# A change to a kernel

A Trainium2 kernel in Tile for eight cores. Each change is traced through the code before it is run; then its result is given, and at the end why.

## The inputs

From the reference program:

~~~python
D_MODEL = 1024
BATCH = 1
SEQ = 256
DEPTH = 2
CHUNK = 64
MIX_WIDTH = D_MODEL
RWKV_HEADS = 8
RWKV_HEAD_DIM = 64
RWKV_WIDTH = RWKV_HEADS * RWKV_HEAD_DIM
DECAY_LORA = 64
ICL_LORA = 64
GATE_LORA = 128
RWKV_IN = 3 * RWKV_WIDTH + DECAY_LORA + ICL_LORA + GATE_LORA
RET_HEADS = 4
RET_QK_DIM = 64
RET_V_DIM = 128
RET_QK_WIDTH = RET_HEADS * RET_QK_DIM
RET_V_WIDTH = RET_HEADS * RET_V_DIM
RET_IN = 2 * RET_QK_WIDTH + 2 * RET_V_WIDTH
PROJ_WIDTH = RWKV_IN + RET_IN
D_FF = 2816
ROPE_BASE = 10000.0
NORM_EPS = 1e-6
LN_X_EPS = 64e-5
kernel_name = "hybrid_rwkv7_retnet_macaron_trunk"
_drawn_inputs = setup_float32
def setup_float32(seed: int = 0) -> dict:
    key = jax.random.key(0)
    ks = jax.random.split(key, 32)
    f32 = jnp.float32
    def nrm(k, shape, scale):
        return jax.random.normal(k, shape, f32) * scale
    decay_speed = -7.0 + 5.0 * jnp.linspace(0.0, 1.0, RWKV_WIDTH, dtype=f32) ** 0.85 + 0.5
    return {
        "x": nrm(ks[0], (BATCH, SEQ, D_MODEL), 1.0),
        "ffn1_norm": 1.0 + nrm(ks[1], (DEPTH, D_MODEL), 0.1),
        "ffn1_w_gate": nrm(ks[2], (DEPTH, D_MODEL, D_FF), D_MODEL ** -0.5),
        "ffn1_w_up": nrm(ks[3], (DEPTH, D_MODEL, D_FF), D_MODEL ** -0.5),
        "ffn1_w_down": nrm(ks[4], (DEPTH, D_FF, D_MODEL), D_FF ** -0.5),
        "mix_norm": 1.0 + nrm(ks[5], (DEPTH, D_MODEL), 0.1),
        "w_in": nrm(ks[6], (DEPTH, D_MODEL, PROJ_WIDTH), D_MODEL ** -0.5),
        "shift_mu": jax.random.uniform(ks[7], (DEPTH, RWKV_IN), f32),
        "w0": decay_speed[None, :] + nrm(ks[8], (DEPTH, RWKV_WIDTH), 0.1),
        "w_lora_up": nrm(ks[9], (DEPTH, DECAY_LORA, RWKV_WIDTH), 0.1),
        "a0": nrm(ks[10], (DEPTH, RWKV_WIDTH), 0.1),
        "a_lora_up": nrm(ks[11], (DEPTH, ICL_LORA, RWKV_WIDTH), 0.5 * ICL_LORA ** -0.5),
        "g_lora_up": nrm(ks[12], (DEPTH, GATE_LORA, RWKV_WIDTH), GATE_LORA ** -0.5),
        "k_k": 0.85 + nrm(ks[13], (DEPTH, RWKV_WIDTH), 0.05),
        "k_a": 1.0 + nrm(ks[14], (DEPTH, RWKV_WIDTH), 0.05),
        "r_k": nrm(ks[15], (DEPTH, RWKV_HEADS, RWKV_HEAD_DIM), 0.1),
        "ln_x_w": 1.0 + nrm(ks[16], (DEPTH, RWKV_WIDTH), 0.1),
        "ln_x_b": nrm(ks[17], (DEPTH, RWKV_WIDTH), 0.01),
        "w_out": nrm(ks[18], (DEPTH, MIX_WIDTH, D_MODEL), MIX_WIDTH ** -0.5),
        "ffn2_norm": 1.0 + nrm(ks[19], (DEPTH, D_MODEL), 0.1),
        "ffn2_w_gate": nrm(ks[20], (DEPTH, D_MODEL, D_FF), D_MODEL ** -0.5),
        "ffn2_w_up": nrm(ks[21], (DEPTH, D_MODEL, D_FF), D_MODEL ** -0.5),
        "ffn2_w_down": nrm(ks[22], (DEPTH, D_FF, D_MODEL), D_FF ** -0.5),
        "final_norm": 1.0 + nrm(ks[23], (D_MODEL,), 0.1),
    }
def setup_float32(seed=0):
    import zlib
    import numpy as np
    out = dict(_drawn_inputs(seed))
    spreads = {}
    factors = {'k_k': 3.041, 'ln_x_b': 8.0}
    for name, (base, spread) in spreads.items():
        noise = np.random.default_rng([zlib.crc32(name.encode()), seed]).standard_normal(out[name].shape)
        drawn = base * np.exp(spread * noise) if base else spread * noise
        out[name] = __import__('jax').numpy.asarray(drawn.astype(out[name].dtype))
    for name, factor in factors.items():
        out[name] = (out[name] * factor).astype(out[name].dtype)
    return out
def setup_inputs():
    return {k: jnp.asarray(v).astype(jnp.bfloat16) for k, v in setup_float32(0).items()}
~~~

## The kernel

This version passes the check below. Parts that the changes do not touch are left out, as marked.

~~~python
import math
import numpy as np
import ml_dtypes
import concourse.bass as bass
from concourse import mybir
BF = mybir.dt.bfloat16
F32 = mybir.dt.float32
A = mybir.AluOpType
AF = mybir.ActivationFunctionType
G = [list(range(8))]
AX = ("core_a", "core_b", "hbm")
CDEC = 0.5 * math.exp(-0.5)
def input_shard_spec():
    v = (None, AX)
    return {
        "ffn1_w_gate": (None, None, AX), "ffn1_w_up": (None, None, AX), "ffn1_w_down": (None, None, AX),
        "ffn2_w_gate": (None, None, AX), "ffn2_w_up": (None, None, AX), "ffn2_w_down": (None, None, AX),
        "w_out": (None, None, AX), "mix_norm": v, "ffn2_norm": v, "final_norm": (AX,),
        "w0": v, "a0": v, "k_k": v, "k_a": v, "ln_x_w": v, "ln_x_b": v, "r_k": (None, AX, None),
        "w_lora_up": (None, None, AX), "a_lora_up": (None, None, AX), "g_lora_up": (None, None, AX),
    }
def _consts():
# ... lines 23 to 26 left out
    eye = np.eye(128)
# ... lines 28 to 65 left out
    dec = np.zeros((4, 128, 384))
# ... lines 67 to 76 left out
    dec = dec.astype(np.float32).astype(ml_dtypes.bfloat16)
    return big, off, dec
def kernel(tc, ins, outs):
    nc = tc.nc
    with (
        tc.sbuf_pool(name="sb", bufs=1) as sb,
        tc.sbuf_pool(name="tmp", bufs=1) as tp,
        tc.psum_pool(name="ps", bufs=1) as pp,
        nc.allow_low_precision(reason="bf16 operands, fp32 accumulation"),
        tc.manual_schedule(engines={mybir.EngineType.Activation, mybir.EngineType.PE, mybir.EngineType.DVE,
                                    mybir.EngineType.Pool}),
    ):
        Kern(tc, ins, outs, sb, tp, pp).run()
class Kern:
    def __init__(self, tc, ins, outs, sb, tp, pp):
        self.tc, self.nc, self.ins, self.outs = tc, tc.nc, ins, outs
        self.sb, self.tp, self.pp = sb, tp, pp
    def ps(self, name):
        return self.pp.tile([128, 512], F32, name=name, tag="ps", bufs=4)
    def pl(self, name):
        return self.pp.tile([128, 512], F32, name=name, tag="lw", bufs=4)
    def mm(self, out, lhsT, rhs, start=True, stop=True):
        return self.nc.tensor.matmul(out, lhsT=lhsT, rhs=rhs, start=start, stop=stop, skip_group_check=True)
    def act(self, out, in_, f, **kw):
        return self.nc.scalar.activation(out, in_, f, **kw)
    def tt(self, out, a, b, op=A.mult):
        return self.nc.vector.tensor_tensor(out, a, b, op=op)
    def ts(self, out, a, s1, s2=None, op0=A.mult, op1=None):
        if op1 is None:
            return self.nc.vector.tensor_scalar(out, a, s1, None, op0=op0)
        return self.nc.vector.tensor_scalar(out, a, s1, s2, op0=op0, op1=op1)
    def stt(self, out, a, s, b, op0, op1):
        return self.nc.vector.scalar_tensor_tensor(out, a, s, b, op0=op0, op1=op1)
    def run(self):
        nc, sb, ins = self.nc, self.sb, self.ins
        sy, ac, gp = nc.sync, nc.scalar, nc.gpsimd
        big, self.off, dec = _consts()
        cdram = nc.inline_tensor(big, name="cbig")
        ddram = nc.inline_tensor(dec, name="cdec")
        nc.scalar.preload_act_table_set("silu_and_others")
        xin = sb.tile([128, 2, 1024], BF, name="xin", tag="io")
        for h in range(2):
            sy.dma_start(out=xin[:, h, :], in_=ins["x"][0][h * 128:(h + 1) * 128, :])
        self.cst = sb.tile([128, big.shape[1]], BF, name="cst")
        ac.dma_start(out=self.cst[:, 0:128], in_=cdram[:, 0:128])
        g1r = sb.tile([8, 128], BF, name="g1r")
        ac.dma_start(out=g1r[:], in_=ins["ffn1_norm"][0].rearrange("(k p) -> k p", p=128))
        self.lq = []
        wgu0 = self.load_gu(0, 1, step=2)
        self.ld(8, False)
        pid = sy.snap(sy.partition_id())
        self.pid = pid
        xo = sb.tile([128, 2, 128], BF, name="xo")
# ... lines 130 to 135 left out
        pr_ = sb.tile([24, 64], BF, name="prows")
        rows = [ins["w0"][:, :], ins["a0"][:, :], ins["k_k"][:, :], ins["k_a"][:, :], ins["r_k"][:, 0, :],
                ins["ln_x_w"][:, :], ins["ln_x_b"][:, :]]
        sm = []
        gr = sb.tile([7, 128], BF, name="gr")
        sm.append((gr[0:2, :], ins["mix_norm"][:, :]))
        sm.append((gr[2:4, :], ins["ffn2_norm"][:, :]))
        sm.append((gr[4:5, :], ins["ffn1_norm"][1][bass.ds(pid * 128, 128)].unsqueeze(0)))
        sm.append((gr[5:7, :], mu[:, 1664:1792]))
        for i, s in enumerate(rows):
            sm.append((pr_[2 * i:2 * i + 2, :], s))
        for i in range(2):
            sm.append((pr_[14 + 2 * i:16 + 2 * i, :], mu[:, 1536 + 64 * i:1600 + 64 * i]))
        for i, o in enumerate((512, 0, 1024)):
            sm.append((pr_[18 + 2 * i:20 + 2 * i, :], mu[:, bass.ds(o + pid * 64, 64)]))
        lwr = sb.tile([128, 2, 2, 128], BF, name="lwr")
        gp.memset(lwr[:], 0.0)
        for i, n in enumerate(("w_lora_up", "a_lora_up")):
            for h in range(2):
                pr = slice(h * 64, h * 64 + 64)
                sm.append((lwr[pr, :, i, pr], ins[n][:, :, :].rearrange("l k c -> k l c")))
        self.glu = sb.tile([128, 2, 64], BF, name="glu")
        sm.append((self.glu[:], ins["g_lora_up"][:, :, :].rearrange("l k c -> k l c")))
        self.dec = sb.tile([128, 384], BF, name="dec")
        sm.append((self.dec[:], ddram[bass.ds(pid // 2, 1), :, :].rearrange("o p c -> (o p) c")))
        big_ = [(self.cst[:, 128:], cdram[:, 128:])] + [None] * 9
        n = 0
        for bg in big_:
            for o_, i_ in sm[n:n + 3]:
                sy.dma_start(out=o_, in_=i_)
            n += 3
            if bg:
                sy.dma_start(out=bg[0], in_=bg[1])
            else:
                self.ld(1, False)
        self.fing = sb.tile([128, 128], BF, name="fing")
        self.epsn = sb.tile([128, 1], F32, name="epsn")
        gp.memset(self.epsn[:], 1e-6)
        self.epsx = sb.tile([128, 1], F32, name="epsx")
        gp.memset(self.epsx[:], 64e-5)
        self.lnh = sb.tile([128, 1], F32, name="lnh")
        gp.memset(self.lnh[:], math.log(0.5))
        self.ones = sb.tile([128, 128], F32, name="ones")
        gp.memset(self.ones[:], 1.0)
        self.oneb = sb.tile([8, 128], BF, name="oneb")
        gp.memset(self.oneb[:], 1.0)
        self.xg = [sb.tile([128, 8, 258], BF, name=f"xg{i}") for i in range(3)]
        for t in self.xg:
            gp.memset(t[:, :, 0:2], 0.0)
        self.xg = self.xg + self.xg
        self.ssq = {i: sb.tile([8, 514], BF, name=f"ssq{i}") for i in (1, 4)}
        self.sst = {i: [sb.tile([128, 8, 1], F32, name=f"sst{i}{h}") for h in range(2)] for i in (2, 3, 5)}
        self.mhalf = sb.tile([128, 1], F32, name="mhalf")
        gp.memset(self.mhalf[:], -0.5)
        self.deferred = []
        self.s1 = [sb.tile([1, 514], BF, name=f"s1{i}") for i in range(2)]
        for t in self.s1:
            gp.memset(t[:], 0.0)
        self.hb = [[sb.tile([128, 3, 128], BF, name=f"hb{j}{h}") for h in range(2)] for j in range(2)]
        for j in range(2):
            for h in range(2):
                gp.memset(self.hb[j][h][:, 1, :], 0.0)
        self.hall = [[(sb.tile([128, 8, 256], BF, name=f"hall{i}_{h}a"), sb.tile([128, 8, 128], BF, name=f"hall{i}_{h}b"))
                      for h in range(2)] for i in range(2)]
        self.hall = self.hall + self.hall
        self.mxr = [sb.tile([128, 8, 128], BF, name=f"mxr{i}") for i in range(2)]
        self.mxw = [sb.tile([128, 8, 128], BF, name=f"mxw{i}") for i in range(2)]
        self.fin = [sb.tile([128, 8, 65], F32, name=f"fin{h}") for h in range(2)]
# ... lines 204 to 211 left out
        self.xhi = sb.tile([128, 256], BF, name="xhi")
        self.xlo = sb.tile([128, 256], BF, name="xlo")
        gp.memset(self.xlo[:], 0.0)
        self.RB = sb.tile([128, 257], F32, name="RB")
        self.RQ = sb.tile([128, 256], F32, name="RQ")
        self.RT = sb.tile([128, 129], F32, name="RT")
# ... lines 218 to 242 left out
    def prep(self, gr):
        nc, sb = self.nc, self.sb
        eye = self.c("eye")
        p = self.ps("pprm")
        self.mm(p[:, 0:7], gr[:], eye[0:7, 0:7])
        self.gs = sb.tile([128, 7], F32, name="gs")
        self.ts(self.gs[:], p[:, 0:7], 1.0)
        self.mugd = self.gs[:, 5:7]
        for i in (0, 1, 4):
            self.ts(self.gs[:, i:i + 1], self.gs[:, i:i + 1], 0.5)
    def prep2(self, pr_, lwr):
        nc, sb = self.nc, self.sb
        eye = self.c("eye")
# ... lines 256 to 258 left out
        self.vec = v = sb.tile([128, 12, 2], F32, name="vec")
        self.ts(v[:], p2[:, 0:24].rearrange("p (i l) -> p i l", l=2), 1.0)
        self.vd = sb.tile([128, 6, 2], F32, name="vd")
# ... lines 262 to 266 left out
        self.lw = sb.tile([128, 2, 3, 128], BF, name="lw")
        self.brk = sb.tile([128, 2, 128], BF, name="brk")
        self.cen = sb.tile([128, 2, 2, 128], BF, name="cen2")
# ... lines 270 to 277 left out
    def c(self, k):
        a, b = self.off[k]
        return self.cst[:, a:b]
    def chunk(self, gate, out, in_):
        def go(gated):
            if gated and gate is not None:
                self.nc.gpsimd.memset(gate, 0.0)
            self.nc.sync.dma_start(out=out, in_=in_)
        self.lq.append(go)
    def ld(self, n, gated=True):
        for _ in range(min(n, len(self.lq))):
            self.lq.pop(0)(gated)
    def load_gu(self, l, w, step=4):
        t = self.sb.tile([128, 8 * 704 + 64], BF, name=f"wgu{l}{w}", tag="wgu", bufs=2)
        v = t[:, 0:5632].rearrange("p (k c) -> p k c", k=8)
        self.nc.gpsimd.memset(t[:, 5632:], 0.0)
        for k in range(0, 8, step):
            for i, n in enumerate(("gate", "up")):
                src = self.ins[f"ffn{w}_w_{n}"][l].rearrange("(k p) c -> p k c", p=128)
                o = k * 704 + i * 352
                self.chunk(t[0:1, o:o + 1], v[:, k:k + step, i * 352:(i + 1) * 352], src[:, k:k + step, :])
        return t
    def load_wd(self, l, w):
        t = self.sb.tile([128, 8, 3, 128], BF, name=f"wd{l}{w}", tag="wd", bufs=2)
        src = self.ins[f"ffn{w}_w_down"][l].rearrange("(r j) c -> r j c", r=8)
        for r in (0, 4):
            self.chunk(t[0:1, r, 0, 0:1], t[0:117, r:r + 4].rearrange("p r b c -> p r (b c)"),
                       src[r:r + 4, 0:351, :].rearrange("r (p b) c -> p r (b c)", b=3))
        self.chunk(None, t[117:118, :, 0, :], src[:, 351:352, :].rearrange("r o c -> o r c"))
        return t
    def load_win(self, l):
        pid = self.pid
        t = self.sb.tile([128, 8, 768], BF, name=f"win{l}", tag="win", bufs=2)
        src = self.ins["w_in"][l].rearrange("(k p) c -> p k c", p=128)
        hd = pid // 2
        def dm(o, n, s):
            self.chunk(t[0:1, 0, o:o + 1], t[:, :, o:o + n], src[:, :, s])
# ... lines 315 to 323 left out
    def load_wo(self, l):
        w = self.sb.tile([128, 8, 128], BF, name=f"wow{l}", tag="wow", bufs=2)
        r = self.sb.tile([128, 8, 128], BF, name=f"wor{l}", tag="wor", bufs=2)
        src = self.ins["w_out"][l]
        for h in range(2):
            pr = slice(h * 64, h * 64 + 64)
            self.chunk(w[h * 64:h * 64 + 1, 0, 0:1], w[pr], src[0:512, :].rearrange("(r q) d -> q r d", q=64))
            self.chunk(r[h * 64:h * 64 + 1, 0, 0:1], r[pr], src[512:1024, :].rearrange("(r q) d -> q r d", q=64))
        return w, r
    def bcast(self, dst, src, pat):
        cc = self.cc
        sem = cc.sems[self.nsem]
        self.nsem += 1
        inc = cc.remote_dma_broadcast_einops(dst, src, remote_sem=sem, repeat=pat)
        cc.wait_inc(sem, inc, acquire=[dst])
    def startup(self, xin, xo, g1r):
        nc, sb = self.nc, self.sb
        ident = self.c("eye")
        g1f = sb.tile([128, 8], F32, name="g1f")
        wm = sb.tile([128, 256], BF, name="warm")
        nc.vector.memset(wm[:], 0.0)
        pw = self.ps("pwarm")
        for _ in range(16):
            self.mm(pw[:, 0:256], wm[:, 0:128], wm[:])
        self.wm = wm
# ... lines 349 to 351 left out
        junk = sb.tile([128, 1024], BF, name="junk")
        ssqt = sb.tile([128, 2], F32, name="ssqt")
        xg = self.xg[0]
        for h in range(2):
            for j in range(2):
                p = self.pp.tile([128, 512], BF, name="pst", tag="ps", bufs=4)
# ... lines 358 to 371 left out
        for h in range(2):
            m = sb.tile([128, 1], F32, name=f"mean0{h}")
# ... lines 374 to 376 left out
    def own_x(self):
        p = self.pp.tile([128, 256], BF, name="pst", tag="ps", bufs=4)
        for h in range(2):
            self.nc.tensor.transpose(p[:, h * 128:(h + 1) * 128], self.xo[:, h, :], self.c("eye"))
        self.ts(self.xhi[:], p[:], 1.0)
    def norm_R(self, h, m):
        r = self.tp.tile([128, 1], F32, name=f"rst{h}")
        self.nc.gpsimd.tensor_tensor(r[:], m, self.mhalf[:], op=A.pow)
        d = self.tp.tile([128, 128], F32, name=f"dgr{h}")
        self.ts(d[:], self.c("eye"), r[:])
        p = self.ps("psR")
        self.mm(p[:, 0:128], self.ones[:, :], d[:])
        self.act(self.RB[:, 1 + h * 128:129 + h * 128], p[:, 0:128], AF.Copy)
    def sum_m(self, xi, h):
        m = self.tp.tile([128, 1], F32, name=f"msum{h}")
        self.nc.vector.reduce_sum(m[:], self.sst[xi][h][:], axis=mybir.AxisListType.XY)
        return m[:]
    def send_x(self, hs, ps, s, gi, xo):
# ... lines 395 to 397 left out
        for h, p in zip(hs, ps):
            xs = tp.tile([128, 128], BF, name=f"xs{h}")
            self.ts(xs[:], p, self.gs[:, gi:gi + 1])
            self.bcast(self.xg[xo][:, :, 2 + h * 128:130 + h * 128], xs[:], "R p c -> S p R c")
        for h, p in zip(hs, ps):
            sq = tp.tile([128, 128], BF, name=f"sq{h}")
            self.act(sq[:], p, AF.Square, scale=s)
            sqs.append(sq)
        def rest():
            for h, p, sq in zip(hs, ps, sqs):
                q = self.ps("psq")
                if to_ffn:
                    self.mm(q[:, 0:1], sq[:], self.c("onec"))
                    sm = tp.tile([128, 1], F32, name=f"smt{h}")
# ... lines 412 to 426 left out
    def run_deferred(self):
        d, self.deferred = self.deferred, []
        for fn in d:
            fn()
    def ffn(self, fi, wgu, wd, xi, xo, gi, first=False, last=False, prep=None, loads=0):
        nc, tp = self.nc, self.tp
        xg = self.xg[xi]
        MB = (118, 117, 117)
        w = lambda k, b, t: wgu[:, k * 704 + t * 352 + b:k * 704 + t * 352 + b + 382:3]
        def gu(p, b, h, t, k):
            self.mm(p[:, 0:128], w(k, b, t), xg[:, k, 2 + h * 128:130 + h * 128], start=(k == 0), stop=(k == 7))
        R = lambda M, h: self.RB[:M, 1 + h * 128:129 + h * 128]
        def ev1(p, b, h):
            M = MB[b]
            t1 = tp.tile([128, 128], BF, name="t1", bufs=3)
            self.tt(t1[:M], p[:M, 0:128], R(M, h))
            sl = tp.tile([128, 128], BF, name="sil", bufs=3)
            self.act(sl[:M], t1[:M], AF.Silu)
            return sl
        def ev2(p, sl, b, h):
            M = MB[b]
            rs = tp.tile([128, 128], F32, name="rs", bufs=2)
            self.tt(rs[:M], sl[:M], R(M, h))
            hb = self.hb[fi % 2][h]
            self.tt(hb[:M, b, :], p[:M, 0:128], rs[:M])
            if b == 1:
                self.bcast(self.hall[fi][h][0][:118], hb[:118, 0:2, :].rearrange("p b c -> p (b c)"), "R p c -> S p R c")
            elif b == 2:
                self.bcast(self.hall[fi][h][1][:117], hb[:117, 2, :], "R p c -> S p R c")
        PG, PU = [None] * 3, [None] * 3
# ... lines 457 to 483 left out
        GB, UB, SB = [None] * 3, [None] * 3, [None] * 3
        def gB(b):
            GB[b] = self.ps(f"pg{b}")
            for k in range(8):
                gu(GB[b], b, 1, 0, k)
        def uB(b):
            UB[b] = self.pl(f"pu{b}")
            for k in range(8):
                gu(UB[b], b, 1, 1, k)
        gB(0)
        if not first:
            self.norm_R(1, self.sum_m(xi, 1))
        gB(1)
# ... lines 497 to 506 left out
        if prep:
            self.own_x()
            prep()
        if not (fi == 1):
            nc.scalar.preload_act_table_set("natural_log_exp_and_others")
        if last:
            return self.final(fi, wd)
        for h in range(2):
            pd = self.ps(f"pd{h}")
            sl = slice(h * 128, h * 128 + 128)
            if not first:
                self.mm(pd[:, 0:128], self.c("eye2"), self.xhi[:, sl], start=True, stop=False)
                self.mm(pd[:, 0:128], self.c("eye2"), self.xlo[:, sl], start=False, stop=False)
            for b in range(3):
                M = MB[b]
                for r in range(8):
                    self.mm(pd[:, 0:128], wd[:M, r, b, :], self.hsl(fi, h, b, M, r),
                            start=(first and b == 0 and r == 0), stop=(b == 2 and r == 7))
                if h == 1 and b == 0:
                    pend()
                if first and b == 1:
                    self.mm(pd[:, 0:128], self.c("eye2"), self.xhi[:, sl], start=False, stop=False)
            rest = self.send_x([h], [pd[:, 0:128]], 0.5, gi, xo)
            if h == 0:
                pend = rest
            else:
                self.deferred.append(rest)
    def hsl(self, fi, h, b, M, r):
        a, c = self.hall[fi][h]
        return c[:M, r, :] if b == 2 else a[:M, r, b * 128:b * 128 + 128]
    def final(self, fi, wd):
        nc, tp, sb = self.nc, self.tp, self.sb
        for h in range(2):
            pd = self.pl(f"pd{h}")
            payf = sb.tile([128, 65], F32, name=f"pay{h}")
            pay = payf[:].bitcast(BF)
# ... lines 543 to 545 left out
            for b in range(3):
                M = 118 if b == 0 else 117
                for r in range(8):
                    self.mm(pd[:, 0:128], self.hsl(fi, h, b, M, r), wd[:M, r, b, :], start=False,
                            stop=(b == 2 and r == 7))
            self.tt(pay[:, 0:128], pd[:, 0:128], self.fing[:])
            jk = tp.tile([128, 128], BF, name="jk")
            self.act(jk[:], pd[:, 0:128], AF.Square, scale=0.5, accum_out=payf[:, 64:65])
            self.bcast(self.fin[h][:], payf[:], "R p c -> S p R c")
        o = sb.tile([128, 2, 8, 128], BF, name="o", tag="io")
        for h in range(2):
            fv = self.fin[h][:].bitcast(BF)
            st = sb.tile([128, 1], F32, name=f"st{h}")
            nc.vector.reduce_sum(st[:], self.fin[h][:, :, 64:65], axis=mybir.AxisListType.XY)
            l2 = sb.tile([128, 1], F32, name=f"l2{h}")
            self.act(l2[:], st[:], AF.Ln, scale=1.0 / 1024, bias=self.epsn[:])
            rr = sb.tile([128, 1], F32, name=f"rr{h}")
            self.act(rr[:], l2[:], AF.Exp, scale=-0.5, bias=self.lnh[:])
            self.ts(o[:, h, 0:5, :], fv[:, 0:5, 0:128], rr[:])
            self.act(o[:, h, 5:8, :], fv[:, 5:8, 0:128], AF.Copy, scale=rr[:])
            nc.sync.dma_start(out=self.outs[0][0][h * 128:(h + 1) * 128, :],
                              in_=o[:, h].rearrange("p r c -> p (r c)"))
    def fill(self, n):
        while self.fq and n > 0:
            c, fn = self.fq.pop(0)
            fn()
            n -= c
    def mixer(self, l, win, wo, xi, xo, gi):
        nc, tp = self.nc, self.tp
        gp = nc.gpsimd
        xg = self.xg[xi]
        V = lambda i: self.vec[:, i, l:l + 1]
        VD = lambda i: self.vd[:, i, l:l + 1]
        wow, wor = wo
        f = lambda n, sh, dt=BF: tp.tile(sh, dt, name=n)
        HP = [slice(0, 64), slice(64, 128)]
        v2 = lambda t: t[:].rearrange("p (c t) -> p c t", c=2)
        eye64, lev, mg = self.c("eye64"), self.c("lev"), self.c("maskg")
        def proj(p, col, ks):
            for k in ks:
                for h in range(2):
                    self.mm(p[HP[h], 0:129], win[:, k, col:col + 64], xg[:, k, 1 + 128 * h:130 + 128 * h],
                            start=(k == 0), stop=(k == 7))
        def mulR(name, p):
            a = f("sa_" + name, [128, 129])
            self.tt(a[:], p[:, 0:129], self.RT[:])
            return a
        def shift(name, a, mu, eng=None):
            d = f("sd_" + name, [128, 128])
            (eng or nc.vector).tensor_tensor(d[:], a[:, 0:128], a[:, 1:129], op=A.subtract)
            s = f("ss_" + name, [128, 128])
            self.stt(s[:], d[:], mu, a[:, 1:129], A.mult, A.add)
            return s
        gau = f("gau", [128, 257])
        qku = f("qku", [128, 256])
        rv = f("rv", [128, 256])
        pgd = self.ps("pgdA")
        for k in range(8):
            self.mm(pgd[:, 0:129], win[:, k, 128:256], xg[:, k, 1:130], start=(k == 0), stop=(k == 7))
        self.run_deferred()
        self.ld(11 if l == 0 else 4)
        self.act(gau[:, 0:129], pgd[:, 0:129], AF.Copy)
        def retA():
            pqk = self.ps("pqkA")
            for k in range(8):
                self.mm(pqk[:, 0:128], win[:, k, 448:576], xg[:, k, 2:130], start=(k == 0), stop=(k == 7))
            prv = self.ps("prvA")
            for k in range(8):
                self.mm(prv[:, 0:128], xg[:, k, 2:130], win[:, k, 576:704], start=(k == 0), stop=(k == 7))
            self.act(qku[:, 0:128], pqk[:, 0:128], AF.Copy)
            self.act(rv[:, 0:128], prv[:, 0:128], AF.Copy)
        if l == 1:
            retA()
        if self.p2:
            self.p2()
# ... lines 621 to 624 left out
        for j, o in enumerate((0, 257)):
            for h in range(2):
                self.mm(pR[HP[h], 0:129], self.oneb[:, 0:64], q[:, o + 128 * h:o + 129 + 128 * h],
                        start=(j == 0), stop=(j == 1))
        proj(p_wd, 0, range(3, 8))
# ... lines 630 to 634 left out
        proj(p_k, 320, range(8))
        a_wd = mulR("wd", p_wd)
        s_wd = shift("wd", a_wd, V(7))
        tw = f("tw", [128, 128])
        self.act(tw[:], s_wd[:], AF.Tanh)
        for pq_ in HP:
            gp.tensor_copy(self.RB[pq_, 0:129], self.RT[0:64, :])
            gp.tensor_copy(self.RB[pq_, 129:257], self.RT[64:128, 1:129])
        p_ad = self.pl("p_ad")
        proj(p_ad, 64, range(8))
        p_r = self.pl("p_r")
        proj(p_r, 256, range(8))
        pz = self.ps("pz")
        self.mm(pz[:, 0:128], self.lw[:, l, 0, :], tw[:])
        if l == 0:
            retA()
        self.ret_fill(l, win, xg, gau, qku, rv, V, mulR, proj)
        T = self.T
        self.fill(8)
        a_k = mulR("k", p_k)
        s_k = shift("k", a_k, V(9))
        th = f("th", [128, 128], F32)
        self.act(th[:], pz[:, 0:128], AF.Tanh, scale=0.5, bias=VD(0))
        kk = f("kk", [128, 128])
        self.ts(kk[:], s_k[:], V(2))
        a_ad = mulR("ad", p_ad)
        ei = f("ei", [128, 2, 65])
        ksq = f("ksq", [128, 129])
        gp.memset(ei[:, :, 0:1], 1.0)
        gp.memset(ksq[:, 0:1], 0.0)
        gp.tensor_copy(self.RQ[0:64, :], self.RB[0:64, 1:257])
        gp.tensor_tensor(self.RQ[64:128, :], self.RB[64:128, 1:257], self.RB[64:128, 1:257], op=A.mult)
        if l == 0:
            self.ld(4)
        cs = f("cs", [128, 128], F32)
        for c in range(2):
            sl = slice(c * 64, c * 64 + 64)
            nc.vector.tensor_tensor_scan(cs[:, sl], th[:, sl], self.ones[:, 0:64], 0.0, op0=A.add, op1=A.add)
        a_r = mulR("r", p_r)
        d_r = f("sd_r", [128, 128])
        gp.tensor_tensor(d_r[:], a_r[:, 0:128], a_r[:, 1:129], op=A.subtract)
        pa = self.ps("pa")
        self.mm(pa[:, 0:128], self.lw[:, l, 1, :], a_ad[:, 1:129], start=True, stop=False)
        self.mm(pa[:, 0:128], self.lw[:, l, 2, :], a_ad[:, 0:128], start=False, stop=True)
        self.tt(ksq[:, 1:129], kk[:], kk[:])
        self.fill(8)
        pq = self.ps("pq")
        self.mm(pq[:, 0:2], ksq[:, 1:129], self.c("bmc"))
        self.mm(pq[:, 2:4], ksq[:, 0:128], self.c("bmc"))
        en = f("en", [128, 2, 64])
        dcy = f("dcy", [128, 2], F32)
        csv = cs[:].rearrange("p (c t) -> p c t", c=2)
        ta = f("ta", [128, 128])
        self.act(ta[:], pa[:, 0:128], AF.Tanh, scale=0.5, bias=VD(1))
        self.act(ei[:, :, 1:65], csv, AF.Exp, scale=-CDEC)
        self.act(en[:], csv, AF.Exp, scale=CDEC)
        km = f("km", [128, 128])
        self.act(km[:], ta[:], AF.Identity, scale=VD(2), bias=VD(3))
        self.act(dcy[:], csv[:, :, 63], AF.Exp, scale=-CDEC)
        KR = f("KR", [128, 2, 2, 64])
        BK = f("BK", [128, 2, 2, 64])
        b2 = f("b2", [128, 128])
        self.stt(b2[:], ta[:], 1.0, kk[:], A.add, A.mult)
        self.tt(KR[:, 0], v2(kk), ei[:, :, 0:64])
        self.tt(BK[:, 0], v2(b2), en[:])
        lam = f("lam", [128, 4], F32)
        self.ts(lam[:], pq[:, 0:4], -2e-24, op0=A.min)
        nc.vector.reciprocal(lam[:], lam[:])
        self.fill(8)
        PG = [self.ps(f"pgram{h}") for h in range(2)]
        CP = HP
        for h in range(2):
            for c in range(2):
                self.mm(PG[h][CP[c], 0:64], BK[HP[h], 0, c, :], KR[HP[h], 0, c, :])
                self.mm(PG[h][CP[c], 256:320], KR[HP[h], 0, c, :], BK[HP[h], 0, c, :])
        fl = lambda t, i: t[:, i].rearrange("p c t -> p (c t)")
        ptm = self.ps("ptm")
        self.mm(ptm[:, 0:128], fl(BK, 0), self.c("eye"))
        self.mm(ptm[:, 256:384], fl(KR, 0), self.c("eye"))
        ZW = [[None] * 6 for _ in range(2)]
        for h in range(2):
            zw = f(f"ZW{h}0", [128, 128])
            self.stt(zw[:, 0:64], PG[h][:, 256:320], lam[:, 2 + h:3 + h], lev[:, 0:64], A.mult, A.mult)
            self.stt(zw[:, 64:128], PG[h][:, 0:64], lam[:, h:h + 1], mg[:, 0:64], A.mult, A.mult)
            ZW[h][0] = zw
        Zc = lambda h, i, c: ZW[h][i][CP[c], 0:64]
        Wc = lambda h, i, c: ZW[h][i][CP[c], 64:128]
        PTW = [self.pl(f"ptw{h}") for h in range(2)]
        def initT(h):
            for c in range(2):
                self.mm(PTW[h][CP[c], 0:64], Wc(h, 0, c), eye64[CP[c]], start=True, stop=False)
                self.mm(PTW[h][CP[c], 64:128], eye64[CP[c]], Wc(h, 0, c), start=False, stop=False)
        def hopT(i, h):
            n = 128 if i < 4 else 64
            for c in range(2):
                self.mm(PTW[h][CP[c], 0:64], Wc(h, i, c), Zc(h, i, c), start=False, stop=True)
            if i < 4:
                for c in range(2):
                    self.mm(PTW[h][CP[c], 64:128], Zc(h, i, c), Wc(h, i, c), start=False, stop=True)
            zw = f(f"ZW{h}{i + 1}", [128, 128])
            self.tt(zw[:, 0:n], PTW[h][:, 0:n], lev[:, 64 + i * 128:64 + i * 128 + n])
            ZW[h][i + 1] = zw
        PY = [None, None]
        Y = [f(f"Y{h}", [128, 128]) for h in range(2)]
        def hopY(i, h):
            for c in range(2):
                self.mm(PY[h][CP[c], 0:128], Zc(h, i, c), Y[h][CP[c], :], start=False, stop=True)
            Yn = f(f"Y{h}", [128, 128])
            self.act(Yn[:], PY[h][:, 0:128], AF.Copy)
            Y[h] = Yn
        for h in range(2):
            self.act(Y[h][:, 0:64], ptm[:, h * 64:h * 64 + 64], AF.Copy, scale=lam[:, h:h + 1])
        for h in range(2):
            initT(h)
            hopT(0, h)
        s_r = f("ss_r", [128, 128])
        self.stt(s_r[:], d_r[:], V(10), a_r[:, 1:129], A.mult, A.add)
        self.tt(KR[:, 1], v2(s_r), ei[:, :, 1:65])
        kh = f("kh", [128, 128])
        self.tt(kh[:], s_k[:], km[:])
        self.tt(BK[:, 1], v2(kh), en[:])
        T["kh"], T["s_r"] = kh, s_r
        for h in range(2):
            for c in range(2):
                self.mm(PG[h][CP[c], 64:128], BK[HP[h], 0, c, :], KR[HP[h], 1, c, :])
                self.mm(PG[h][CP[c], 128:256], BK[HP[h], 1, c, :], KR[HP[h], :, c, :])
        self.mm(ptm[:, 128:256], fl(BK, 1), self.c("eye"))
        for h in range(2):
            self.stt(Y[h][:, 64:128], PG[h][:, 64:128], lam[:, h:h + 1], mg[:, 64:128], A.mult, A.mult)
        tm = f("tm", [128, 3, 128])
        self.act(tm[:, 0:2], ptm[:, 128:384].rearrange("p (i c) -> p i c", i=2), AF.Copy)
        if l == 0:
            self.ld(3)
        else:
            self.ld(5)
        for h in range(2):
            hopT(1, h)
        GK = [f(f"GK{h}", [128, 128]) for h in range(2)]
        for h in range(2):
            self.tt(GK[h][:], PG[h][:, 128:256], mg[:, 128:256])
        def hopY0(h):
            PY[h] = self.pl(f"pY{h}")
            for c in range(2):
                self.mm(PY[h][CP[c], 0:128], eye64[CP[c]], Y[h][CP[c], :], start=True, stop=False)
            hopY(0, h)
        for h in range(2):
            hopY0(h)
        self.fill(4)
        for h in range(2):
            hopT(2, h)
        for h in range(2):
            hopY(1, h)
        self.fill(4)
        for h in range(2):
            hopT(3, h)
        for h in range(2):
            hopY(2, h)
        self.fill(5)
        for h in range(2):
            hopT(4, h)
# ... lines 795 to 797 left out
        ptv = self.ps("ptv")
        self.mm(ptv[:, 0:128], a_v[:, 1:129], self.cen[:, l, 0, :], start=True, stop=False)
        self.mm(ptv[:, 0:128], a_v[:, 0:128], self.cen[:, l, 1, :], start=False, stop=True)
        self.ts(tm[:, 2], ptv[:, 0:128], 1.0)
        self.fill(4)
        for h in range(2):
            hopY(4, h)
        ktok = lambda c, h: tm[CP[c], 0, HP[h]]
        Ktok = lambda c, h: tm[CP[c], 1, HP[h]]
        Vtok = lambda c, h: tm[CP[c], 2, HP[h]]
        pav = self.ps("pav")
        for h in range(2):
            for c in range(2):
                self.mm(pav[CP[c], h * 64:h * 64 + 64], GK[h][CP[c], 0:64], Vtok(c, h))
        av = f("av", [128, 2, 64])
        self.ts(av[:], pav[:, 0:128].rearrange("p (h c) -> p h c", h=2), 1.0)
        AV = lambda c, h: av[CP[c], h, :]
# ... lines 815 to 818 left out
        Q = lambda c, h: Y[h][CP[c], 0:64]
        E = lambda c, h: Y[h][CP[c], 64:128]
        OY = [None, None]
        def initOY(c):
            p = self.pl(f"pOY{c}")
            for h in range(2):
                o = HP[h]
                fin = (c == 0 and h == 0)
                self.mm(p[o, 0:64], AV(c, h), E(c, h), start=True, stop=False)
                self.mm(p[o, 0:64], Vtok(c, h), GK[h][CP[c], 64:128], start=False, stop=fin)
            OY[c] = p
# ... lines 830 to 833 left out
        PS = [p01, p01, p2]
# ... lines 835 to 839 left out
        MF = [None, None]
# ... lines 841 to 850 left out
        S = [f(f"S{ch}", [128, 64]) for ch in range(3)]
        def stS(ch):
            o = HP[hn[ch]]
            self.ts(S[ch][o, :], PS[ch][o, 0:64], decs[ch])
        def stM(ch):
            o = HP[hn[ch]]
            nx = ch + 1
            self.mm(PS[nx][HP[hn[nx]], 0:64], Ms[nx % 2][o, :], S[ch][o, :], start=False, stop=True)
        def stO(ch):
            o = HP[hn[ch]]
            self.mm(OY[(ch + 1) % 2][o, 0:64], S[ch][o, :], Fs[(ch + 1) % 2][o, :], start=False, stop=True)
        def addM(c):
            Ms[c] = f(f"Ms{c}", [128, 64])
            self.tt(Ms[c][:], MF[c][:, 0:64], eye64, A.add)
        def addF(c):
            Fs[c] = f(f"Fs{c}", [128, 64])
            self.tt(Fs[c][:], MF[c][:, 64:128], KR[:, 1, c, :], A.add)
        stS(0)
        addM(1)
# ... lines 870 to 872 left out
        stO(0)
        stS(1)
        stM(1)
        addF(0)
        stO(1)
        stS(2)
        stO(2)
        self.fill(100)
        pms, u0, g1, g2 = self.rout
        nc.scalar.preload_act_table_set("natural_log_exp_and_others")
        ysq = f("ysq", [128, 128])
        ug = f("ug", [128, 128], F32)
        lm = f("lm", [128, 128], F32)
        pv = self.ps("pv")
# ... lines 887 to 897 left out
        for c in range(2):
            sl = slice(c * 64, c * 64 + 64)
            self.tt(ug[:, sl], OY[c][:, 0:64], g1[:, sl])
        mr = f("mr", [128, 128])
        self.tt(mr[:], u0[:], rm[:])
        self.bcast(self.mxr[l][:], mr[:], "R p c -> S p R c")
        un = f("un", [128, 128], F32)
# ... lines 905 to 909 left out
        for _ in range(30):
            self.mm(pw[:, 0:128], self.wm[:, 0:128], self.wm[:, 0:128])
        pds = [self.pl("pd0"), self.pl("pd1")]
        for h in range(2):
            sl = slice(h * 128, h * 128 + 128)
            self.mm(pds[h][:, 0:128], self.c("eye"), self.xhi[:, sl], start=True, stop=False)
            self.mm(pds[h][:, 0:128], self.c("eye"), self.xlo[:, sl], start=False, stop=False)
        for src, w in ((self.mxr[l], wor), (self.mxw[l], wow)):
            for r in range(8):
                for h in range(2):
                    self.mm(pds[h][:, 0:128], w[HP[h], r, :], src[HP[h], r, :], start=False,
                            stop=(src is self.mxw[l] and r == 7))
        nc.scalar.preload_act_table_set("silu_and_others")
        self.deferred.append(self.send_x([0, 1], [p[:, 0:128] for p in pds], 1.0, gi, xo))
    def ret_fill(self, l, win, xg, gau, qku, rv, V, mulR, proj):
        nc, tp, gp = self.nc, self.tp, self.nc.gpsimd
        f = lambda n, sh, dt=BF: tp.tile(sh, dt, name=n)
        self.T = T = {}
        q = self.fq
        P = lambda fn: q.append((1, fn))
        add = lambda fn: q.append((0, fn))
        def new(k, t):
            T[k] = t
            return t
        def mmk(key, sl, lw, rhs, mids={}):
            def one(k):
                if k == 0:
                    new(key, self.ps(key))
                self.mm(T[key][sl], lw(k), rhs(k), start=(k == 0), stop=(k == 7))
            for k in range(8):
                if k in mids:
                    mids[k]()
                P(lambda k=k: one(k))
        hh = (slice(0, 128), slice(0, 128))
        mmk("pqkB", hh, lambda k: win[:, k, 448:576], lambda k: xg[:, k, 130:258])
        def m1():
            add(lambda: self.act(qku[:, 128:256], T["pqkB"][:, 0:128], AF.Copy))
            add(lambda: gp.tensor_tensor(new("qk", f("qk", [128, 256]))[:], qku[:], self.RQ[:], op=A.mult))
            add(lambda: gp.tensor_tensor(new("r1", f("r1", [128, 256]))[:], T["qk"][:], self.c("cos"), op=A.mult))
        mmk("pgdB", hh, lambda k: win[:, k, 128:256], lambda k: xg[:, k, 130:258], {4: m1})
        def m2():
            add(lambda: self.act(gau[:, 129:257], T["pgdB"][:, 0:128], AF.Copy))
            add(lambda: gp.tensor_tensor(new("ga", f("ga", [128, 257]))[:], gau[:], self.RB[:, 0:257], op=A.mult))
            add(lambda: gp.tensor_tensor(new("gd_", f("gd_", [128, 256]))[:], T["ga"][:, 0:256], T["ga"][:, 1:257], op=A.subtract))
        mmk("prvB", hh, lambda k: xg[:, k, 130:258], lambda k: win[:, k, 576:704], {4: m2})
        def vone(k):
            if k == 0:
                new("p_v", self.ps("p_v"))
            proj(T["p_v"], 384, [k])
        for k in range(8):
            if k == 2:
                add(lambda: self.act(rv[:, 128:256], T["prvB"][:, 0:128], AF.Copy))
            P(lambda k=k: vone(k))
        P(lambda: self.mm(new("prt", self.ps("prt"))[:, 0:256], self.c("perm"), T["qk"][:]))
        add(lambda: new("a_v", mulR("v", T["p_v"])))
        add(lambda: self.stt(new("gsf", f("gsf", [128, 256]))[:], T["gd_"][:], self.mugd[:, l:l + 1], T["ga"][:, 1:257], A.mult, A.add))
        add(lambda: gp.tensor_tensor(new("rkp", f("rkp", [128, 128]))[:], T["s_r"][:], T["kh"][:], op=A.mult))
        def m3():
            add(lambda: self.act(new("tg", f("tg", [128, 256]))[:], T["gsf"][:], AF.Tanh, scale=0.5))
            add(lambda: self.tt(new("r2", f("r2", [128, 256]))[:], T["prt"][:, 0:256], self.c("sin")))
            add(lambda: gp.tensor_tensor(new("sdv", f("sdv", [128, 128]))[:], T["a_v"][:, 0:128], T["a_v"][:, 1:129], op=A.subtract))
        def m4():
            add(lambda: self.tt(new("qr", f("qr", [64, 256]))[:], T["r1"][0:64, :], T["r2"][0:64, :], A.add))
            add(lambda: self.tt(new("kr", f("kr", [64, 256]))[:], T["r1"][64:128, :], T["r2"][64:128, :], A.add))
        mmk("prg", (slice(0, 64), slice(0, 256)), lambda k: win[:, k, 704:768], lambda k: xg[:, k, 2:258], {1: m3, 4: m4})
        def sc1():
            p = new("psc", self.ps("psc"))
            self.mm(p[:, 0:256], T["kr"][:, 0:128], T["qr"][:])
        P(sc1)
        P(lambda: self.mm(T["psc"][:, 256:384], T["kr"][:, 128:256], T["qr"][:, 128:256]))
        add(lambda: self.act(new("rgu", f("rgu", [64, 256]))[:], T["prg"][0:64, 0:256], AF.Copy))
        add(lambda: gp.tensor_tensor(new("rgp", f("rgp", [64, 256]))[:], T["rgu"][:], self.RB[0:64, 1:257], op=A.mult))
        add(lambda: self.ts(new("sg", f("sg", [128, 256]))[:], T["tg"][:], 0.5, 0.5, op0=A.mult, op1=A.add))
        P(lambda: self.mm(new("pb", self.ps("pb"))[:, 0:128], self.brk[:, l, :], T["rkp"][:]))
        add(lambda: self.tt(new("sc", f("sc", [128, 384]))[:], T["psc"][:, 0:384], self.dec[:]))
        def gate():
            p = new("pgg", self.ps("pgg"))
            for h in range(2):
                self.mm(p[h * 64:h * 64 + 64, 0:128], self.glu[:, l, :], T["sg"][:, h * 128:h * 128 + 128])
# ... lines 989 to 992 left out
        def outp():
            p = new("po", self.ps("po"))
            self.mm(p[:, 0:256], rv[:, 0:128], T["sc"][:, 0:256], start=True, stop=False)
            self.mm(p[:, 128:256], rv[:, 128:256], T["sc"][:, 256:384], start=False, stop=True)
# ... lines 997 to 1001 left out
        def ms():
            p = new("pms", self.ps("pms"))
            for h in range(2):
                self.mm(p[h * 64:h * 64 + 64, 0:128], self.c("m128"), T["osq"][:, h * 128:h * 128 + 128])
        P(ms)
        def gated():
            u0 = new("u0", f("u0", [128, 128]))
            for h in range(2):
                sl = slice(h * 128, h * 128 + 128)
                self.tt(u0[h * 64:h * 64 + 64, :], T["po"][0:64, sl], T["sgl"][:, sl])
        add(gated)
        add(lambda: self.stt(new("g2", f("g2", [128, 128]))[:], T["bv"][:], V(6), T["gg"][:], A.add, A.mult))
        def done():
            self.rout = (T["pms"], T["u0"], T["g1"], T["g2"])
        add(done)
~~~

## The check

Each version is built for the chip and then run in the instruction-level simulator with its race detector on. The run must end, and the outputs must be finite and agree with the reference within bounds. A version can fail by a data race, a semaphore race, a deadlock, NaN or inf, wrong values, a read of memory that it has not written, or a refusal by the build. The simulator fills memory that was never written with NaN and refuses most reads of bytes that still belong to an earlier tile. Tile gives a tile its slot at its first write; tiles of one tag take their slots in the order in which the code first writes them, while other ready work may be reordered; a deadlock over slots is found when the kernel is built.

## Change 1, to the kernel above

~~~diff
--- before.py
+++ after.py
@@ -157,18 +157,20 @@
         self.glu = sb.tile([128, 2, 64], BF, name="glu")
         sm.append((self.glu[:], ins["g_lora_up"][:, :, :].rearrange("l k c -> k l c")))
         self.dec = sb.tile([128, 384], BF, name="dec")
-        sm.append((self.dec[:], ddram[bass.ds(pid // 2, 1), :, :].rearrange("o p c -> (o p) c")))
-        big_ = [(self.cst[:, 128:], cdram[:, 128:])] + [None] * 9
+        big_ = [(self.cst[:, 128:], cdram[:, 128:])] + [None] * 4
         n = 0
         for bg in big_:
-            for o_, i_ in sm[n:n + 3]:
+            for o_, i_ in sm[n:n + 5]:
                 sy.dma_start(out=o_, in_=i_)
-            n += 3
+            n += 5
             if bg:
                 sy.dma_start(out=bg[0], in_=bg[1])
             else:
                 self.ld(1, False)
+        assert n >= len(sm)
         self.fing = sb.tile([128, 128], BF, name="fing")
+        self.chunk(self.dec[0:1, 0:1], self.dec[:], ddram[bass.ds(pid // 2, 1), :, :].rearrange("o p c -> (o p) c"))
+        self.lq = self.lq[:6] + self.lq[-1:] + self.lq[6:-1]
         self.epsn = sb.tile([128, 1], F32, name="epsn")
         gp.memset(self.epsn[:], 1e-6)
         self.epsx = sb.tile([128, 1], F32, name="epsx")
@@ -514,6 +516,8 @@
         for h in range(2):
             pd = self.ps(f"pd{h}")
             sl = slice(h * 128, h * 128 + 128)
+            if first and h == 1:
+                self.warm(20, pd)
             if not first:
                 self.mm(pd[:, 0:128], self.c("eye2"), self.xhi[:, sl], start=True, stop=False)
                 self.mm(pd[:, 0:128], self.c("eye2"), self.xlo[:, sl], start=False, stop=False)
@@ -570,6 +574,10 @@
             c, fn = self.fq.pop(0)
             fn()
             n -= c
+    def warm(self, n, p=None):
+        p = p if p is not None else self.wb
+        for _ in range(n):
+            self.mm(p[:, 384:512], self.wm[:, 0:128], self.wm[:, 0:128], start=False, stop=True)
     def mixer(self, l, win, wo, xi, xo, gi):
         nc, tp = self.nc, self.tp
         gp = nc.gpsimd
@@ -603,7 +611,7 @@
         for k in range(8):
             self.mm(pgd[:, 0:129], win[:, k, 128:256], xg[:, k, 1:130], start=(k == 0), stop=(k == 7))
         self.run_deferred()
-        self.ld(11 if l == 0 else 4)
+        self.ld(18 if l == 0 else 4)
         self.act(gau[:, 0:129], pgd[:, 0:129], AF.Copy)
         def retA():
             pqk = self.ps("pqkA")
@@ -646,22 +654,25 @@
         proj(p_r, 256, range(8))
         pz = self.ps("pz")
         self.mm(pz[:, 0:128], self.lw[:, l, 0, :], tw[:])
-        if l == 0:
-            retA()
+        self.wb = None
         self.ret_fill(l, win, xg, gau, qku, rv, V, mulR, proj)
         T = self.T
         self.fill(8)
         a_k = mulR("k", p_k)
-        s_k = shift("k", a_k, V(9))
+        d_k = f("sd_k", [128, 128])
+        self.tt(d_k[:], a_k[:, 0:128], a_k[:, 1:129], A.subtract)
+        a_ad = mulR("ad", p_ad)
+        s_k = f("ss_k", [128, 128])
+        self.stt(s_k[:], d_k[:], V(9), a_k[:, 1:129], A.mult, A.add)
         th = f("th", [128, 128], F32)
         self.act(th[:], pz[:, 0:128], AF.Tanh, scale=0.5, bias=VD(0))
         kk = f("kk", [128, 128])
         self.ts(kk[:], s_k[:], V(2))
-        a_ad = mulR("ad", p_ad)
         ei = f("ei", [128, 2, 65])
         ksq = f("ksq", [128, 129])
         gp.memset(ei[:, :, 0:1], 1.0)
         gp.memset(ksq[:, 0:1], 0.0)
+        gp.tensor_tensor(ksq[:, 1:129], kk[:], kk[:], op=A.mult)
         gp.tensor_copy(self.RQ[0:64, :], self.RB[0:64, 1:257])
         gp.tensor_tensor(self.RQ[64:128, :], self.RB[64:128, 1:257], self.RB[64:128, 1:257], op=A.mult)
         if l == 0:
@@ -676,8 +687,7 @@
         pa = self.ps("pa")
         self.mm(pa[:, 0:128], self.lw[:, l, 1, :], a_ad[:, 1:129], start=True, stop=False)
         self.mm(pa[:, 0:128], self.lw[:, l, 2, :], a_ad[:, 0:128], start=False, stop=True)
-        self.tt(ksq[:, 1:129], kk[:], kk[:])
-        self.fill(8)
+        self.fill(12 if l == 0 else 8)
         pq = self.ps("pq")
         self.mm(pq[:, 0:2], ksq[:, 1:129], self.c("bmc"))
         self.mm(pq[:, 2:4], ksq[:, 0:128], self.c("bmc"))
@@ -694,13 +704,15 @@
         KR = f("KR", [128, 2, 2, 64])
         BK = f("BK", [128, 2, 2, 64])
         b2 = f("b2", [128, 128])
+        lam = f("lam", [128, 4], F32)
+        self.ts(lam[:], pq[:, 0:4], -2e-24, op0=A.min)
+        nc.vector.reciprocal(lam[:], lam[:])
         self.stt(b2[:], ta[:], 1.0, kk[:], A.add, A.mult)
         self.tt(KR[:, 0], v2(kk), ei[:, :, 0:64])
         self.tt(BK[:, 0], v2(b2), en[:])
-        lam = f("lam", [128, 4], F32)
-        self.ts(lam[:], pq[:, 0:4], -2e-24, op0=A.min)
-        nc.vector.reciprocal(lam[:], lam[:])
         self.fill(8)
+        if l == 0:
+            self.fill(8)
         PG = [self.ps(f"pgram{h}") for h in range(2)]
         CP = HP
         for h in range(2):
@@ -744,34 +756,29 @@
             Y[h] = Yn
         for h in range(2):
             self.act(Y[h][:, 0:64], ptm[:, h * 64:h * 64 + 64], AF.Copy, scale=lam[:, h:h + 1])
-        for h in range(2):
-            initT(h)
-            hopT(0, h)
         s_r = f("ss_r", [128, 128])
         self.stt(s_r[:], d_r[:], V(10), a_r[:, 1:129], A.mult, A.add)
         self.tt(KR[:, 1], v2(s_r), ei[:, :, 1:65])
+        self.fill(4)
+        for h in range(2):
+            initT(h)
+            hopT(0, h)
+        self.fill(3)
+        for h in range(2):
+            for c in range(2):
+                self.mm(PG[h][CP[c], 64:128], BK[HP[h], 0, c, :], KR[HP[h], 1, c, :])
+        for h in range(2):
+            self.stt(Y[h][:, 64:128], PG[h][:, 64:128], lam[:, h:h + 1], mg[:, 64:128], A.mult, A.mult)
         kh = f("kh", [128, 128])
         self.tt(kh[:], s_k[:], km[:])
-        self.tt(BK[:, 1], v2(kh), en[:])
         T["kh"], T["s_r"] = kh, s_r
-        for h in range(2):
-            for c in range(2):
-                self.mm(PG[h][CP[c], 64:128], BK[HP[h], 0, c, :], KR[HP[h], 1, c, :])
-                self.mm(PG[h][CP[c], 128:256], BK[HP[h], 1, c, :], KR[HP[h], :, c, :])
-        self.mm(ptm[:, 128:256], fl(BK, 1), self.c("eye"))
-        for h in range(2):
-            self.stt(Y[h][:, 64:128], PG[h][:, 64:128], lam[:, h:h + 1], mg[:, 64:128], A.mult, A.mult)
-        tm = f("tm", [128, 3, 128])
-        self.act(tm[:, 0:2], ptm[:, 128:384].rearrange("p (i c) -> p i c", i=2), AF.Copy)
         if l == 0:
             self.ld(3)
         else:
             self.ld(5)
         for h in range(2):
             hopT(1, h)
-        GK = [f(f"GK{h}", [128, 128]) for h in range(2)]
-        for h in range(2):
-            self.tt(GK[h][:], PG[h][:, 128:256], mg[:, 128:256])
+        self.tt(BK[:, 1], v2(kh), en[:])
         def hopY0(h):
             PY[h] = self.pl(f"pY{h}")
             for c in range(2):
@@ -779,12 +786,20 @@
             hopY(0, h)
         for h in range(2):
             hopY0(h)
-        self.fill(4)
         for h in range(2):
             hopT(2, h)
         for h in range(2):
+            for c in range(2):
+                self.mm(PG[h][CP[c], 128:256], BK[HP[h], 1, c, :], KR[HP[h], :, c, :])
+        self.mm(ptm[:, 128:256], fl(BK, 1), self.c("eye"))
+        GK = [f(f"GK{h}", [128, 128]) for h in range(2)]
+        for h in range(2):
+            self.tt(GK[h][:], PG[h][:, 128:256], mg[:, 128:256])
+        tm = f("tm", [128, 3, 128])
+        self.act(tm[:, 0:2], ptm[:, 128:384].rearrange("p (i c) -> p i c", i=2), AF.Copy)
+        for h in range(2):
             hopY(1, h)
-        self.fill(4)
+        self.fill(8 if l == 0 else 4)
         for h in range(2):
             hopT(3, h)
         for h in range(2):
@@ -876,7 +891,9 @@
         addF(0)
         stO(1)
         stS(2)
+        self.warm(6, T["po"])
         stO(2)
+        self.warm(4, T["po"])
         self.fill(100)
         pms, u0, g1, g2 = self.rout
         nc.scalar.preload_act_table_set("natural_log_exp_and_others")
@@ -935,13 +952,19 @@
             def one(k):
                 if k == 0:
                     new(key, self.ps(key))
+                self.wb = T[key]
                 self.mm(T[key][sl], lw(k), rhs(k), start=(k == 0), stop=(k == 7))
             for k in range(8):
                 if k in mids:
                     mids[k]()
                 P(lambda k=k: one(k))
         hh = (slice(0, 128), slice(0, 128))
-        mmk("pqkB", hh, lambda k: win[:, k, 448:576], lambda k: xg[:, k, 130:258])
+        if l == 0:
+            mmk("pqkA", hh, lambda k: win[:, k, 448:576], lambda k: xg[:, k, 2:130])
+            mmk("prvA", hh, lambda k: xg[:, k, 2:130], lambda k: win[:, k, 576:704],
+                {4: lambda: add(lambda: self.act(qku[:, 0:128], T["pqkA"][:, 0:128], AF.Copy))})
+        mmk("pqkB", hh, lambda k: win[:, k, 448:576], lambda k: xg[:, k, 130:258],
+            {4: lambda: add(lambda: self.act(rv[:, 0:128], T["prvA"][:, 0:128], AF.Copy))} if l == 0 else {})
         def m1():
             add(lambda: self.act(qku[:, 128:256], T["pqkB"][:, 0:128], AF.Copy))
             add(lambda: gp.tensor_tensor(new("qk", f("qk", [128, 256]))[:], qku[:], self.RQ[:], op=A.mult))
@@ -955,6 +978,7 @@
         def vone(k):
             if k == 0:
                 new("p_v", self.ps("p_v"))
+            self.wb = T["p_v"]
             proj(T["p_v"], 384, [k])
         for k in range(8):
             if k == 2:
~~~

### Trace

1. Hunks in order.
 - Startup loads: `self.dec` leaves `sm`. Small rows go in groups of 5 with 4 big loads instead of groups of 3 with 9. `dec` becomes a chunk placed seventh in `self.lq`.
 - ffn: `self.warm(20, pd)` on columns 384:512 of the ps tile `pd1`, first ffn only.
 - New `warm`, start=False matmuls on zeros.
 - Mixer: `ld(18)` for l=0, and `retA()` for l=0 is dropped.
 - `sd_k`/`ss_k` written out, `a_ad` earlier, `ksq` square moved to Pool, fill 12 for l=0, `lam` earlier, an extra `fill(8)` for l=0 before PG.
 - initT/hopT and Y moved after new fills 4 and 3. `BK[:,1]`, GK, tm later.
 - `warm` on `T["po"]`.
 - ret_fill: for l=0, `pqkA` and `prvA` become queue items (tag ps, 4 slots).

2. Loads. `sm` holds 2+1+1+7+2+3+4+1 = 21 entries: gr 4, rows 7, lora mu 2, r/k/v mu 3, lwr 4, glu 1. Five groups of 5 give n=25, so the assert holds and all are issued. `dec` sits at `lq[6]` and is popped at the latest by `ld(18)` in mixer 0; its reader `sc` comes later in the queue. Five fewer chunks are popped at startup. Whether win is still fully loaded before `pgd` depends on the loads in ffn and the queue built in run, which are left out, so that stays unguessed.

3. Does `warm(20, pd)` read stale PSUM? `pd1` is a fresh tile and its first write is start=False. Per the Trainium skill's PSUM page, a start matmul clears the bits of the whole bank on its quadrants, and a matmul without it overwrites where the bit is clear. Printed earlier ps tiles (`pwarm`, `pst`, `psR`, `pprm`, the 128-column `pg` tiles, `pd0`) open with a start matmul or a transpose and touch fp32 columns below 256 only. So columns 384:512 have clear bits and receive zeros. The later `start=(first and b == 0 and r == 0)` clears again before data enters 0:128. Nobody reads 384:512. Closed by that start.

4. `warm(6, T["po"])`: does `T["po"]` exist? Costs for l=1: pqkB 1-8, pgdB 9-16, prvB 17-24, p_v 25-32, prt 33, prg 34-41, psc 42-43, pb 44, then gate and outp (their P lines are partly left out). Printed fills for l=1: 8+8+8+4+3+4+5+4 = 44. For l=0 all costs shift by 16, so pb is 60, and the printed fills are 8+12+8+8+4+3+8+5+4 = 60. Reaching outp needs fills in lines 815-872, which are left out. The bits in 384:512 were cleared by po's `start=True`, and zeros go there. Open only in the hidden fills.

5. Queue values read too early? `rkp` needs `T["kh"]` and `T["s_r"]` and is popped only after prt (33 in l=1, 49 in l=0). Before the assignment the fills sum to 31 and 43. Fine. `qk` needs RQ: it comes after cost 12 (l=1) or 28 (l=0), while RQ is written after the first 8. `a_v` follows prt; before its read the fills give 40 and 56. Fine.

6. `ksq` on Pool: SBUF bf16 in and out, no PSUM, so legal. `memset` of column 0 and the square of 1:129 are disjoint. Tile orders `kk` (DVE) before it and `pq` after it. Closed.

7. Late BK/KR. `PG[...][64:128]` reads `KR[...,1]`, written before it. `PG[128:256]` and ptm 128:256 read `BK[:,1]`, written after hopT(1). GK and tm follow. In `PG`, the start matmuls write disjoint columns and no accumulation group is open there, so clearing bits does no harm. Values are unchanged.

8. Slots of tag ps, l=0, from `pz` on.
 - `fill(8)`: costs 1-8 write pqkA. Live: pz, pqkA. `th` releases pz.
 - `pa` is written. `fill(12)`: prvA 9-12, the `qku` act releases pqkA, prvA 13-16, pqkB 17-20. It stops at n=0, before the `rv` act.
 - `pq`: live pa, prvA, pqkB, pq, which is four. It fits.
 - `ta` releases pa, `lam` releases pq.

9. Continue, l=0. `fill(8)`: the `rv` act releases prvA, then pqkB 21-24 and pgdB 25-28. Stop, with m1 unpopped. The extra `fill(8)`: m1 (the `qku` act releases pqkB), pgdB 29-32, prvB 33-36. n reaches 0 there. m2 is queued by `{4: m2}` between costs 36 and 37, so `self.act(gau[:, 129:257], T["pgdB"]...)` is not popped. Live: pgdB, prvB (half written).

10. Next come `PG = [self.ps(...)...]`: PG0 and PG1 take slots three and four. Then `ptm = self.ps("ptm")` is a fifth tile with `bufs=4`. Who can free a slot?
 - pgdB: its reader is in m2, popped by the later `fill(4)`.
 - prvB: matmuls 37-40 come after ptm's on PE, and its reader later still.
 - PG0, PG1: last read by the GK `tt`, after hopT(2), and PE writes to them come after ptm.

11. Could ACT run the `gau` act while PE waits? On ACT, between the two lie `self.act(Y[h][:, 0:64], ptm[...], AF.Copy, ...)`, which precede `fill(4)` in the text and read ptm. `tc.manual_schedule` names Activation, PE, DVE and Pool, which reads as keeping the written order on them. Then the Y act waits for ptm, ptm for a slot, and the slot for the `gau` act behind the Y act: a cycle. If ACT work could be moved forward, the ready `gau` act would break it; the Trainium skill does not say.

12. Compare the earlier version: 24 costs before PG finish prvB, with m2 popped after cost 20. Live are prvB, PG0, PG1, ptm, exactly four. l=1 after the change matches up to there; then `fill(4)` starts p_v as a fifth tile. The `rv` act that frees prvB follows only Y acts whose ptm matmuls are already issued, so ACT drains it and PE goes on. No cycle in l=1.

13. Weighing: the l=0 cycle on tag ps at ptm is met while the kernel is built, ahead of any value question. The hidden loads and hidden fills are weaker doubts. The forecast is a slot deadlock caused by the additional `fill(8)` leaving pgdB and prvB both open across PG and ptm.

Verdict before the run: it deadlocks (chance of passing: 24 in 100).

### Result

The version deadlocked.

~~~text
concourse.bass_interp.DeadlockException: Deadlock detected!
Tile ptm_867 (needed by I-868, InstMatmult from kernel.py::99) is waiting for a slot of tag 'ps' of pool 'ps' (bufs=4); all of that tag's slots are held by pgdB_838, pgram0_857, pgram1_858, prvB_852.
Tile wd12_1848 (needed by I-2152, InstDMACopy from kernel.py::287) is waiting for a slot of tag 'wd' of pool 'sb' (bufs=2); all of that tag's slots are held by wd02_571, wd11_574.
If the tiles on a line above must be live at the same time, raise bufs= for their tag or give some of them another tag.
Core 0, ins I-869, InstMatmult from kernel.py::99 deadlocked waiting for instruction I-868, InstMatmult from kernel.py::99 to start in instruction I-869
Core 0, ins I-880, InstActivation from kernel.py::101 deadlocked waiting for instruction I-868, InstMatmult from kernel.py::99 to complete in instruction I-880
Core 0, ins I-880, InstActivation from kernel.py::101 deadlocked waiting for instruction I-869, InstMatmult from kernel.py::99 to complete in instruction I-880
Core 0, ins I-881, InstActivation from kernel.py::101 deadlocked waiting for instruction I-880, InstActivation from kernel.py::101 to start in instruction I-881
Core 0, ins I-885, InstActivation from kernel.py::101 deadlocked waiting for instruction I-881, InstActivation from kernel.py::101 to start in instruction I-885
Core 0, ins I-887, InstTensorTensor from kernel.py::975 deadlocked waiting for instruction I-885, InstActivation from kernel.py::101 to complete in instruction I-887
Core 0, ins I-889, InstTensorTensor from kernel.py::976 deadlocked waiting for instruction I-887, InstTensorTensor from kernel.py::975 to complete in instruction I-889
Core 0, ins I-890, InstMatmult from kernel.py::99 deadlocked waiting for instruction I-869, InstMatmu
~~~

## Trying a fix

Steps 9 to 11 found this fault: ptm_867 at I-868 is the fifth ps tile beside prvB_852, pgdB_838, pgram0_857 and pgram1_858, because the extra `fill(8)` stops at cost 36. The wd12_1848 line is likely a consequence. The repair must finish prvB and pop m2 before PG, then give back four costs later.

~~~diff
--- before.py
+++ after.py
@@ -713,5 +713,5 @@
         self.fill(8)
         if l == 0:
-            self.fill(8)
+            self.fill(12)
         PG = [self.ps(f"pgram{h}") for h in range(2)]
         CP = HP
@@ -800,5 +800,5 @@
         for h in range(2):
             hopY(1, h)
-        self.fill(8 if l == 0 else 4)
+        self.fill(4)
         for h in range(2):
             hopT(3, h)
~~~

With 40 costs before PG, m2's `gau` act precedes the Y acts and frees pgdB, leaving prvB, PG0, PG1 and ptm: four. The next fill starts p_v, and the `rv` act frees prvB. Costs reach 47 before `kh`, below prt at 49, and 60 in total as before, so `po` still exists at `warm`. Both layers now share one slot pattern from `PG` on. Left-out fills, psc and pb held across the chunk chain, and the changed load order remain risks; passing is likelier than not. Chance of passing: 68 in 100.

The patched version passed the check.

The run confirms that both layers now get through the slots of tag ps and that the values and left-out loads and fills raise no fault; the patched version was not run on a chip. The patch cures the fault for the check. It gives up the change's longer fill before `hopT(3, h)` in layer 0, moving those four costs ahead of `PG`. The first hunk was not run without the second, so the need for the second is not proven. The try's sentence that the repair must finish prvB and then give back four costs is also too strict. By the printed queue, a total of 37 costs before `PG` already pops m2, and prvB, though unfinished, is then the only earlier tile beside PG0, PG1 and ptm. No such variant was run.

## Why change 1 failed

A tag with `bufs=4` holds four tiles, each until its last access, and a reader still in the queue comes after whatever the scalar engine is given first. Both rules come from the code and the message. Before the change, layer 0 had 24 queue costs ahead of `PG`, ending exactly after prvB and past m2, so the three new tiles met one unread tile.

On a chip. The build stops while the instructions are being ordered, so no program exists and nothing reaches a chip.

The trace in hindsight. Steps 8 to 10 decided it, and they hold: they give the count, the unpopped m2 and the holders. Step 13 names the holders rightly, but the additional `fill(8)` is not what makes the deadlock: without it the sum would be 28, with m1 unpopped and pqkB and pgdB both held, again one tile too many at ptm. The fault is where the fills stop, and the patched version keeps that call and lengthens it. Step 11 rested on a reading of `tc.manual_schedule`; the chain from I-880 through I-881 to I-885 confirms that order. Steps 2 and 4 left the hidden loads and hidden fills open. The patched version keeps the load hunks and `self.warm(6, T["po"])`, with 60 printed costs in layer 0, so these raise no fault there. For layer 1, the fills are those of change 1, and step 12's finding of no cycle holds.

To carry over. When matmuls are moved into a queue drained by fixed counts, find where each fill stops against the queued readers, and count the PSUM tiles still unread at the next allocation of that tag. A fill that stops just short of a reader queued later on an in-order engine can leave one tile too many.
